# A change to a kernel

A Trainium2 kernel in raw Bass. Each change is traced through the code before it is run; then its result is given, and at the end why.

## The inputs

From the reference program:

~~~python
D_MODEL = 1024
BATCH = 1
SEQ = 2048
DEPTH = 1
N_MIXERS = 4
EPS = 1e-6
Q_BLOCK = 128
CHUNK = 64
ML_HEADS = 8
ML_DV = D_MODEL // ML_HEADS
ML_DQK = D_MODEL // (2 * ML_HEADS)
SB_HEADS = 16
SB_DH = D_MODEL // SB_HEADS
FX_HEADS = 16
FX_DH = D_MODEL // FX_HEADS
GLA_HEADS = 4
GLA_DK = D_MODEL // (2 * GLA_HEADS)
GLA_DV = D_MODEL // GLA_HEADS
GLA_RANK = 16
GLA_TAU = 16.0
D_FF = ((8 * D_MODEL + 3 * 256 - 1) // (3 * 256)) * 256
ML_IN = 2 * ML_HEADS * ML_DQK + 2 * ML_HEADS * ML_DV + 2 * ML_HEADS
SB_IN = 3 * SB_HEADS * SB_DH
FX_IN = 4 * FX_HEADS * FX_DH + FX_HEADS
GLA_IN = 2 * GLA_HEADS * GLA_DK + 2 * GLA_HEADS * GLA_DV + GLA_RANK
kernel_name = 'hybrid_mlstm_stickbreak_fox_gla_trunk'
_drawn_inputs = setup_inputs
def setup_inputs(seed: int = 0) -> dict:
    key = jax.random.key(seed)
    keys = jax.random.split(key, 26)
    f32 = jnp.float32
    def nrm(i, shape, scale):
        return jax.random.normal(keys[i], shape, f32) * scale
    n_ml = len(range(0, DEPTH, N_MIXERS))
    n_sb = len(range(1, DEPTH, N_MIXERS))
    n_fx = len(range(2, DEPTH, N_MIXERS))
    n_gla = len(range(3, DEPTH, N_MIXERS))
    d = D_MODEL
    ml_b_if = jnp.concatenate([
        jnp.broadcast_to(nrm(10, (n_ml, ML_HEADS), 0.1), (n_ml, ML_HEADS)),
        jnp.linspace(3.0, 6.0, ML_HEADS, dtype=f32)[None, :] + nrm(11, (n_ml, ML_HEADS), 0.1)], axis=-1)
    return {
        'x': nrm(0, (BATCH, SEQ, d), 1.0),
        'mix_norm_g': 1.0 + nrm(1, (DEPTH, d), 0.05),
        'ffn_norm_g': 1.0 + nrm(2, (DEPTH, d), 0.05),
        'ffn_w_gate': nrm(3, (DEPTH, d, D_FF), d ** -0.5),
        'ffn_w_up': nrm(4, (DEPTH, d, D_FF), d ** -0.5),
        'ffn_w_down': nrm(5, (DEPTH, D_FF, d), D_FF ** -0.5),
        'ml_w_in': nrm(6, (n_ml, d, ML_IN), d ** -0.5),
        'ml_b_if': ml_b_if,
        'ml_norm_g': 1.0 + nrm(7, (n_ml, ML_HEADS * ML_DV), 0.05),
        'ml_w_out': nrm(8, (n_ml, ML_HEADS * ML_DV, d), (ML_HEADS * ML_DV) ** -0.5),
        'sb_w_in': nrm(9, (n_sb, d, SB_IN), d ** -0.5),
        'sb_w_out': nrm(12, (n_sb, SB_HEADS * SB_DH, d), (SB_HEADS * SB_DH) ** -0.5),
        'fx_w_in': nrm(13, (n_fx, d, FX_IN), d ** -0.5),
        'fx_b_f': jnp.linspace(2.0, 5.0, FX_HEADS, dtype=f32)[None, :] + nrm(14, (n_fx, FX_HEADS), 0.1),
        'fx_q_norm_g': 1.0 + nrm(15, (n_fx, FX_DH), 0.05),
        'fx_k_norm_g': 1.0 + nrm(16, (n_fx, FX_DH), 0.05),
        'fx_w_out': nrm(17, (n_fx, FX_HEADS * FX_DH, d), (FX_HEADS * FX_DH) ** -0.5),
        'gla_w_in': nrm(18, (n_gla, d, GLA_IN), d ** -0.5),
        'gla_w_gate_up': nrm(19, (n_gla, GLA_RANK, GLA_HEADS * GLA_DK), GLA_RANK ** -0.5),
        'gla_b_gate': nrm(20, (n_gla, GLA_HEADS * GLA_DK), 0.1),
        'gla_norm_g': 1.0 + nrm(21, (n_gla, GLA_HEADS * GLA_DV), 0.05),
        'gla_w_out': nrm(22, (n_gla, GLA_HEADS * GLA_DV, d), (GLA_HEADS * GLA_DV) ** -0.5),
    }
def setup_inputs(seed=0):
    import zlib
    import numpy as np
    out = dict(_drawn_inputs(seed))
    spreads = {}
    factors = {}
    for name, (base, spread) in spreads.items():
        noise = np.random.default_rng([zlib.crc32(name.encode()), seed]).standard_normal(out[name].shape)
        drawn = base * np.exp(spread * noise) if base else spread * noise
        out[name] = jnp.asarray(drawn.astype(out[name].dtype))
    for name, factor in factors.items():
        out[name] = (out[name] * factor).astype(out[name].dtype)
    return out
~~~

## The kernel

This version passes the check below. Parts that the changes do not touch are left out, as marked.

~~~python
from contextlib import ExitStack
import concourse.bass as bass
from concourse import mybir
F32 = mybir.dt.float32
F32R = mybir.dt.float32r
BF16 = mybir.dt.bfloat16
ALU = mybir.AluOpType
ACT = mybir.ActivationFunctionType
AX_X = mybir.AxisListType.X
P = 128
D = 1024
SEQ = 2048
# ... lines 13 to 21 left out
NB = 512
# ... lines 23 to 31 left out
PG = BLOCKS // 2
PU = 7 * PG
# ... lines 34 to 87 left out
def out_at(h, c, jj):
    return h * 16 + OUT_ORDER.index((c, jj)) + 1
def made_of(i, part=0):
    return i if i < 4 else 4 + 3 * (i - 4) + part
def mlstm_layer(nc, x, mix_norm_g, ffn_norm_g, w_gate, w_up, w_down, w_in, b_if, norm_g, w_out, out):
# ... lines 93 to 95 left out
    w_out_k = w_out[0].rearrange("(k p) n -> p k n", p=P)
# ... lines 97 to 99 left out
    with ExitStack() as ctx:
        def sem(name):
            return ctx.enter_context(nc.semaphore(name))
# ... lines 103 to 115 left out
        KB = 1024
# ... lines 117 to 158 left out
        wo = [[place(f"wo{jj}_{part}", r_u + 16 * KB * jj + 32 * KB * part, [P, KD, NB], F32R) for part in range(2)]
              for jj in range(2)]
        wo_raw = [place(f"wo_raw{s}", at, [P, 4, NB], F32) for s, at in enumerate((r_b, r_v + 24 * KB))]
# ... lines 162 to 171 left out
        g_in = [place(f"g_in{i}", r_b + 2 * KB * i, [P, NB], F32) for i in range(4)]
        def blocks(name, *runs):
            ats = [at + 2 * KB * i for at, n in runs for i in range(n)]
            return [place(f"{name}_{n}", at, [P, NB], F32) for n, at in enumerate(ats)]
        down = {"B11": blocks("b11", (r_u, 4), (r_u + 32 * KB, 4), (r_u + 8 * KB, 3)),
                "B22": blocks("b22", (r_u + 14 * KB, 1), (r_u + 40 * KB, 4), (r_u + 16 * KB, 4), (r_u + 48 * KB, 2)),
                "B12": blocks("b12", (r_c, 11)),
                "B21": blocks("b21", (r_u + 52 * KB, 2), (r_u + 24 * KB, 4), (r_u + 56 * KB, 4), (r_c + 22 * KB, 1))}
        state = small("state", [P, 4, VW])
        colt = small("colt", [P, TILES, 72])
        ident = small("ident", [P, P])
        mask = small("mask", [P, P])
        negb = [place("negb0", r_a, [P, HEADS, P], F32), small("negb1", [P, HEADS, P])]
        not_first = small("not_first", [HEADS, NB], BF16)
        if_raw = small("if_raw", [P, KD, 2 * HEADS])
        bias = small("bias", [P, 1])
        head_g = small("head_g", [P, HEADS])
        m_end = small("m_end", [HEADS, 1])
        m_prev = small("m_prev", [HEADS, TILES])
        nm_end = small("nm_end", [HEADS, TILES])
        nv = small("nv", [P, 2, 8])
        eps = small("eps", [P, 1])
        junk_at = region(2 * KB)
        junk = place("junk", junk_at, [P, D], BF16)
        hv = small("hv", [P, 10, HEADS])
        assert top[0] <= nc.sbuf_usable_end, (top[0], nc.sbuf_usable_end)
        t2_home = [place(f"t2_home{p}", r_v + 4 * p * KB, [P, NB], F32) for p in range(1, 4)]
        t2_first = [t_rows0[1]] + [place(f"t2_first{i}", r_u + at * KB, [P, NB], F32) for i, at in
                                   enumerate((22, 48, 50))]
        t2_second = [place(f"t2_second{i}", r_q + (16 + 2 * i) * KB, [P, NB], F32) for i in range(4)]
        ps = ctx.enter_context(nc.psum_tensor("ps", [P, 8, NB], F32))
        ops_hbm = nc.dram_tensor("ops_hbm", [HALVES, 7, GROUPS, P, NB], F32, kind="Internal").ap()
        h_hbm = nc.dram_tensor("h_hbm", [SEQ // P, P, D], F32, kind="Internal").ap()
        rows_hbm = nc.dram_tensor("rows_hbm", [HALVES, 2, TILES, HEADS * P], F32, kind="Internal").ap()
        proj_hbm = nc.dram_tensor("proj_hbm", [HALVES, 3, TILES, P, 8, P], F32, kind="Internal").ap()
        def banks(b, n=1):
            return ps[:, b:b + n, :].rearrange("p b n -> p (b n)")
        EPS_SET, IDENT_SET, CONST_SET = 1, 3, 9
        x_loaded = [sem(f"x_loaded{s}") for s in range(8)]
        gain_loaded = sem("gain_loaded")
        if_loaded = sem("if_loaded")
        first_loaded = [sem(f"first_loaded{s}") for s in range(2)]
        raw_loaded = [sem(f"raw_loaded{s}") for s in range(2)]
        raw_v_loaded = {kind: sem(f"raw_v_loaded_{kind}") for kind in ("B11", "B21", "B12", "B22")}
        rows_stored = sem("rows_stored")
        negb_loaded = [sem(f"negb_loaded{s}") for s in range(2)]
        wq_loaded = [sem(f"wq_loaded{s}") for s in range(2)]
# ... lines 219 to 224 stand in the diff
        g_loaded = [sem(f"g_loaded{i}") for i in range(4)]
        p_stored = [sem(f"p_stored{s}") for s in range(2)]
        p_last_stored = sem("p_last_stored")
        p_first_stored = sem("p_first_stored")
        v_stored = sem("v_stored")
        ops_stored = [sem(f"ops_stored{b}") for b in range(2)]
        h_stored = [sem(f"h_stored{i}") for i in range(TILES)]
        res_loaded = [sem(f"res_loaded{s}") for s in range(4)]
        bias_loaded = sem("bias_loaded")
        out_stored = sem("out_stored")
        last_stored = sem("last_stored")
        const_pool = sem("const_pool")
        prep_done = sem("prep_done")
        ones_set = sem("ones_set")
        pool_passed = sem("pool_passed")
        dve_passed = sem("dve_passed")
        ssq_done = sem("ssq_done")
        var_done = sem("var_done")
        lnv_done = sem("lnv_done")
        rstd0_done = sem("rstd0_done")
        rstd_step = sem("rstd_step")
        xn_done = sem("xn_done")
        t_made = sem("t_made")
        t_made_pool = sem("t_made_pool")
        turned = sem("turned")
        op_hi_done = sem("op_hi_done")
        op_lo_done = sem("op_lo_done")
        if_hi_done = sem("if_hi_done")
        if_lo_done = sem("if_lo_done")
        if_done = sem("if_done")
        p_summed = sem("p_summed")
        p_hi_done = sem("p_hi_done")
        p_lo_done = sem("p_lo_done")
        p_fed = sem("p_fed")
        p_act = sem("p_act")
        p_dve = sem("p_dve")
        o_step = sem("o_step")
        o_gated = sem("o_gated")
        gate_dve = sem("gate_dve")
        gate_act = sem("gate_act")
        colt_turned = sem("colt_turned")
        colt_kept = sem("colt_kept")
        darg_done = sem("darg_done")
        k_turned = sem("k_turned")
        dmat_done = sem("dmat_done")
        qw_done = sem("qw_done")
        kw_done = sem("kw_done")
# ... lines 272 to 407 left out
        def _(sp):
# ... lines 409 to 427 left out
            for h in range(HALVES):
# ... lines 429 to 453 left out
                for g in range(2, 4):
                    sp.wait_ge(p_lo_done, h * PU + unit_at(g - 2, 6) + 1)
                    load_raw(g)
                sp.wait_ge(turned, st * OP_UNITS + OP_UNITS)
                load_raw_v("B11")
                sp.wait_ge(p_lo_done, h * PU + unit_at(2, 6) + 1)
                load_raw_v("B21")
                sp.wait_ge(p_lo_done, h * PU + unit_at(3, 6) + 1)
                load_raw_v("B12")
                sp.wait_ge(rows_stored, h * 64 + 64)
                sp.wait_ge(gate_act, (2 * h + 2) * 5)
                sp.wait_ge(gate_dve, (2 * h + 2) * 12)
                load_raw_v("B22")
                sp.wait_ge(p_lo_done, h * PU + V_FIRST + 4 * FEED.index("P7") + 4)
                load_raw(9)
                sp.wait_ge(p_lo_done, h * PU + V_FIRST + 4 * FEED.index("P3") + 4)
                load_raw(8)
                for g in range(10, PG):
                    sp.wait_ge(p_lo_done, h * PU + unit_at(g - 2, 6) + 1)
                    load_raw(g)
                def load_qkc(c):
                    if c >= 2:
                        sp.wait_ge(qw_done, h * 8 + c - 1)
                        sp.wait_ge(s_done, h * 8 + c - 1)
                        sp.wait_ge(k_turned, h * 8 + c - 1)
                    sp.dma_start(qkc[c % 2][:, :, :], proj_hbm[h, 0, c]).then_inc(qkc_loaded[c % 2], 16)
                def load_negb(c):
                    s = c % 2
                    if c >= 2:
                        sp.wait_ge(dmat_done, h * 64 + 8 * (c - 1))
                    sp.dma_start(negb[s][:, :, :].rearrange("p i t -> p (i t)"),
                                 rows_hbm[h, 0, c:c + 1, :].partition_broadcast(P)).then_inc(negb_loaded[s], 16)
                def load_wq(c):
                    s = c % 2
                    if c >= 2:
                        sp.wait_ge(qw_done, h * 8 + c - 1)
                        sp.wait_ge(state_done, h * 32 + 4 * (c - 1))
                    for a in range(2):
                        rows = rows_hbm[h, 1, c, :].rearrange("(g a n) -> a g n", a=2, n=P)
                        sp.dma_start(wq[s][64 * a:64 * a + 64, :, :], rows[a].partition_broadcast(64))\
                            .then_inc(wq_loaded[s], 16)
                def load_v(c):
                    if c == 0:
                        sp.wait_ge(p_stored[0], h * 256 + 256)
                    elif c == 1:
                        sp.wait_ge(p_first_stored, h * 16 + 16)
                    else:
                        sp.wait_ge(n_done, h * 8 + c - 1)
                    sp.dma_start(v1[c % 2][:, :, 0:DV], proj_hbm[h, 1, c]).then_inc(v_loaded[c % 2], 16)
                def load_og(c):
# ... lines 504 to 514 stand in the diff
                load_wo(0, 1)
                sp.wait_ge(p_lo_done, h * PU + unit_at(10, 6) + 1)
                load_wo(0, 0)
                sp.wait_ge(p_stored[0], h * 256 + 128)
                sp.wait_ge(p_stored[1], h * 224 + 128)
                sp.wait_ge(v_stored, h * 64 + 64)
# ... lines 521 to 535 stand in the diff
                load_wo(1, 1)
                load_qkc(3)
                load_negb(3)
                load_og(2)
                load_wq(3)
                load_v(3)
                sp.wait_ge(colt_turned, h + 1)
                sp.dma_start(gain2[:, :], ffn_norm_g[0:1, :].partition_broadcast(P)).then_inc(gain_loaded, 16)
                load_og(3)
                sp.wait_ge(p_last_stored, h * 16 + 16)
                for c in range(4, TILES):
                    load_qkc(c)
                    load_negb(c)
                    load_wq(c)
                    load_v(c)
                    load_og(c)
                sp.wait_ge(wolo_done, h * 16 + 16)
                load_feed(0, 0, 0)
                load_feed(0, 0, 1)
                sp.wait_ge(outp_done, out_at(h, 5, 1))
                load_feed(0, 1, 0)
                load_feed(0, 1, 1)
                with sp.Fori(1, GROUPS) as n:
                    for f in range(2):
                        for s in range(2):
                            sp.wait_ge(w_lo_done, h * NF + n * 14 + (11 + 2 * f + s - 14))
                            load_feed(n, f, s)
                def load_down(i):
                    kind, a, b, _ = DOWN_LOADS[i]
                    cols_ = slice(NB, 2 * NB) if kind[2] == "2" else slice(0, NB)
                    for n in range(a, b):
                        sp.dma_start(down[kind][n][:, :], w_down_k[2 * n + (kind[1] == "2"), :, cols_])\
                            .then_inc(down_loaded[i], 16)
                def load_g(e):
                    if e >= 4:
                        sp.wait_ge(ea_lo_done, past(h * NE + e - 3))
                    sp.dma_start(g_in[e % 4][:, :], ops_hbm[h, STORED.index(DRAIN[e // GROUPS]), e % GROUPS])\
                        .then_inc(g_loaded[e % 4], 16)
                for i, (_, _, _, after) in enumerate(DOWN_LOADS):
                    if i in LOAD_AT:
                        continue
                    sp.wait_ge(fed, h * NF + (NF - 14 + after))
                    load_down(i)
                    if i == 1:
                        sp.wait_ge(w_lo_done, h * NF + (NF - 2))
                        sp.wait_ge(ops_stored[0], h * 672 + 560)
                        sp.wait_ge(ops_stored[1], h * 560 + 448)
                        for e in range(4):
# ... lines 584 to 609 left out
        def _(pool):
# ... lines 611 to 637 left out
            for h in range(HALVES):
                st = 2 * h
                if h:
                    pool.wait_ge(p_lo_done, h * PU + 2)
# ... lines 642 to 689 left out
                for g in (*Q_GROUPS, *O_GROUPS):
# ... lines 691 to 699 left out
                    if g in O_GROUPS:
# ... lines 701 to 714 left out
                        if g == PG - 1:
                            pool.wait_ge(p_fed, h * PU + PU - 1)
# ... lines 717 to 728 left out
                pool.wait_ge(p_fed, h * PU + PU)
# ... lines 730 to 776 left out
        def _(act):
# ... lines 778 to 795 left out
            def proj_hi(h, n):
                if is_value(n):
# ... lines 798 to 803 left out
                    act.wait_ge(p_fed, h * PU + n - PRING + 1)
# ... lines 805 to 809 left out
                elif q in (0, 1, 6):
# ... lines 811 to 813 left out
                if n >= PRING:
                    act.wait_ge(p_fed, h * PU + n - PRING + 1)
# ... lines 816 to 821 left out
            for h in range(HALVES):
# ... lines 823 to 844 left out
                def set_free(g):
                    if g in (8, 9):
                        act.wait_ge(v_stored, h * 64 + (32 if g == 8 else 64))
                    elif g >= 2:
# ... lines 849 to 851 left out
                def keep_unit(g, q):
                    k = pkept[g % 2]
                    x_bank, v_bank = bank_of(g), bank_of(g) + 1
                    if q in (0, 2, 3, 6):
                        act.wait_ge(p_fed, h * PU + unit_at(g, q) + 1)
# ... lines 857 to 865 left out
                    elif q == 6:
                        nc.scalar.copy(k[3][:, :], banks(x_bank)).then_inc(p_act, 1)
                def keep_value(n, i):
                    kind, _ = value_unit(n)
                    s = {"P1": 0, "P6": 1, "P5": 0, "P4": 1}[kind]
                    if i == 0:
                        act.wait_ge(p_fed, h * PU + n + 1)
# ... lines 873 to 909 left out
                else:
                    act.wait_ge(drained, past(h * NE - 2))
                    proj_hi(h, 0)
                    proj_hi(h, 1)
                    act.wait_ge(drained, past(h * NE - 1))
                    proj_hi(h, 2)
                    proj_hi(h, 3)
                    act.wait_ge(drained, past(h * NE))
                    act.wait_ge(p_lo_done, h * PU + 4)
                    op_hi(st, 4)
                    act.wait_ge(out_stored, h * 96)
                    op_hi(st, 5)
                    keep_first(0, 0)
                    op_hi(st, 6)
                    split_if()
                    keep_first(1, 0)
                op_hi(st, 7)
                op_hi(st, 8)
                proj_hi(h, 4)
                if h:
                    act.wait_ge(t_made_pool, st * 8 + 8)
                op_hi(st, 9)
                act.wait_ge(xn_done, st * TILES + TILES)
                proj_hi(h, 5)
                op_hi(st, 10)
                keep_first(0, 2)
                op_hi(st, 11)
                op_hi(st, 12)
                keep_first(1, 2)
                proj_hi(h, 6)
                op_hi(st, 13)
                proj_hi(h, 7)
                gate_part(0, 0)
                op_hi(st, 14)
                op_hi(st, 15)
                def sigmoid(g, i, k):
                    step = h * 28 + 7 * (g - 8) + 2 * i - (1 if g == PG - 1 and i == 3 else 0)
                    tile = pkept[g % 2][k][:, :]
                    if k != 3:
                        act.wait_ge(p_dve, dve_at(h, g, {0: 1, 2: 2, 1: 3}[k]))
                        nc.scalar.activation(tile, tile, ACT.Exp, scale=-1.0).then_inc(o_step, 1)
                        act.wait_ge(o_step, step + 1)
                        nc.scalar.activation(tile, tile, ACT.Ln, bias=1.0).then_inc(o_step, 1)
                        act.wait_ge(o_step, step + 2)
                    else:
                        act.wait_ge(p_act, act_at(h, g, 4))
                        nc.scalar.activation(tile, tile, ACT.Ln, bias=1.0).then_inc(o_step, 1)
                        act.wait_ge(o_step, step + 1)
# ... lines 958 to 965 stand in the diff
                def decay_matrix(c, first=0, last_=HEADS):
                    act.wait_ge(darg_done, h * 8 + c + 1)
                    for i in range(first, last_):
                        nc.scalar.activation(dmat[:, i, :], negb[c % 2][:, i, :], ACT.Exp, bias=colt[:, c, i:i + 1])\
                            .then_inc(dmat_done, 1)
                for n in range(2, PU):
                    g, q = unit_of(n)
                    if (g, q) == (PG - 1, 5):
                        continue
                    keeps = is_value(n) and value_unit(n)[0] in ("P1", "P6", "P5", "P4") and value_unit(n)[1] == 3
                    if n == 5:
                        keep_unit(*unit_of(6))
                    if n > 6 and not is_value(n):
                        keep_unit(g, q)
                    if keeps:
                        keep_value(n, 0)
                    if n + PRING < PU:
                        proj_hi(h, n + PRING)
                    if keeps:
                        keep_value(n, 1)
                    if g == PG - 1:
                        if q == 1:
                            for k in range(4):
                                split_out(0, k)
                        if q == 2:
                            split_out(0, 4)
                            split_out(0, 5)
                        if q == 3:
                            split_out(0, 6)
                            split_out(0, 7)
                        if q == 4:
                            act.wait_ge(colt_kept, h + 1)
                            decay_matrix(0)
                            sigmoid(g, 1, 2)
                            split_out(1, 0)
                            split_out(1, 1)
                        if q == 6:
                            sigmoid(g, 2, 3)
                    if g in O_GROUPS:
                        if q == 2:
                            sigmoid(g, 0, 0)
                        if g < PG - 1 and q == 5:
                            sigmoid(g, 1, 2)
                        if g < PG - 1 and q == 6:
                            sigmoid(g, 2, 1)
                            sigmoid(g, 3, 3)
                    for t in range(2):
# ... lines 1013 to 1071 left out
                def feed_hi(n, q):
# ... lines 1073 to 1075 left out
                    elif q >= 12:
# ... lines 1077 to 1130 left out
                def feed_kept(n, q, b, is_second):
# ... lines 1132 to 1142 left out
                    if q == 0:
                        if b == 0:
                            act.wait_ge(ops_stored[0], h * 672 + n * 56)
                        elif not is_second:
# ... lines 1147 to 1165 left out
                def feed_group(n, b, is_second=False):
                    last = isinstance(n, int) and n == GROUPS - 1
                    for q in range(14):
# ... lines 1169 to 1173 left out
                        elif not last:
                            feed_hi(n + 1, q - RING)
                        elif q >= 10 and q < 13:
# ... lines 1177 to 1188 left out
        def _(dve):
# ... lines 1190 to 1225 left out
            def proj_lo(h, n):
                dve.wait_ge(p_hi_done, h * PU + n + 1)
# ... lines 1228 to 1238 left out
            def value_sums(h, step, k):
                b11, b21, b12, b22 = [raw_v[kind][:, k, :] for kind in ("B11", "B21", "B12", "B22")]
                at, lo = sum_at(h, 4, 0), h * PU + V_FIRST + k + 1
# ... lines 1242 to 1255 left out
            def proj_sums(h, g, step):
                w = raw[g % 2]
                lower, upper, first, second = slice(0, 4), slice(4, 8), slice(0, P), slice(P, 2 * P)
                if step == 0:
# ... lines 1260 to 1262 left out
                    if g >= 2:
                        dve.wait_ge(p_lo_done, h * PU + unit_at(g, 0) + 1)
# ... lines 1265 to 1267 left out
                if step == 1:
                    if g >= 2:
                        dve.wait_ge(p_lo_done, h * PU + unit_at(g, 1) + 1)
# ... lines 1271 to 1273 left out
                if step == 2:
                    dve.wait_ge(p_lo_done, h * PU + unit_at(g, 3) + 1)
# ... lines 1276 to 1292 left out
            for h in range(HALVES):
# ... lines 1294 to 1362 left out
                def add_unit(g, q):
# ... lines 1364 to 1366 left out
                    dve.wait_ge(p_fed, h * PU + unit_at(g, q) + 1)
                    dve.wait_ge(p_act, act_at(h, g, after))
                    nc.vector.tensor_tensor(k[kept_][:, :], banks(bank), k[kept_][:, :], ALU.add).then_inc(p_dve, 1)
                def add_value(n, i):
                    kind, _ = value_unit(n)
                    s = {"P2": 0, "P7": 0, "P3": 1}[kind]
                    dve.wait_ge(p_fed, h * PU + n + 1)
# ... lines 1374 to 1443 left out
                def split_out(jj, k):
                    dve.wait_ge(wohi_done, h * 16 + 8 * jj + k + 1)
                    nc.vector.scalar_tensor_tensor(out=wo[jj][1][:, k, :], in0=wo_raw[k // 4][:, k % 4, :],
                                                   scalar=head_g[:, k:k + 1], in1=wo[jj][0][:, k, :].bitcast(F32),
# ... lines 1448 to 1453 left out
                for n in range(2, PU):
# ... lines 1455 to 1460 left out
                    if n + PRING < PU:
# ... lines 1462 to 1496 left out
                def weigh_queries(c):
                    dve.wait_ge(wq_loaded[c % 2], h * 128 + 32 * (c // 2) + 32)
                    dve.wait_ge(qkc_loaded[c % 2], h * 64 + 16 * (c // 2) + 16)
                    nc.vector.tensor_tensor(qw_of(c)[:, :, :], wq[c % 2][:, :, :], qkc[c % 2][:, 0:4, :], ALU.mult)\
                        .then_inc(qw_done, 1)
# ... lines 1502 to 1535 left out
                    nc.vector.scalar_tensor_tensor(out=hv[:, 0, :], in0=num[:, :, DV], scalar=-1.0,
                                                   in1=colt[:, c, 64:64 + HEADS], op0=ALU.mult, op1=ALU.max)\
                        .then_inc(post_step, 1)
                    dve.wait_ge(post_step, p0 + 1)
                    nc.vector.tensor_tensor(hv[:, 0, :], hv[:, 0, :], num[:, :, DV], ALU.max).then_inc(post_step, 1)
                    dve.wait_ge(post_step, p0 + 2)
                    nc.vector.reciprocal(hv[:, 1, :], hv[:, 0, :]).then_inc(post_step, 1)
                    dve.wait_ge(sq_done, h * 8 + c + 1)
                    nc.vector.tensor_reduce(hv[:, 2, :], hrow[:, :, :], AX_X, ALU.add).then_inc(post_step, 1)
                    dve.wait_ge(post_step, p0 + 4)
                    nc.vector.tensor_tensor(hv[:, 3, :], hv[:, 1, :], hv[:, 1, :], ALU.mult).then_inc(post_step, 1)
                    dve.wait_ge(post_step, p0 + 5)
                    nc.vector.tensor_tensor(hv[:, 4, :], hv[:, 3, :], hv[:, 2, :], ALU.mult).then_inc(post_step, 1)
                    dve.wait_ge(post_step, p0 + 6)
                    nc.vector.tensor_scalar(hv[:, 5, :], hv[:, 4, :], 1.0 / DV, EPS, ALU.mult, ALU.add)\
                        .then_inc(post_step, 1)
                def head_scale_b(c):
                    p0 = h * 88 + c * 11
                    dve.wait_ge(hrs_done, h * 8 + c + 1)
                    nc.vector.tensor_tensor(hv[:, 8, :], hv[:, 7, :], hv[:, 7, :], ALU.mult).then_inc(post_step, 1)
                    dve.wait_ge(post_step, p0 + 8)
                    nc.vector.scalar_tensor_tensor(out=hv[:, 9, :], in0=hv[:, 8, :], scalar=-0.5, in1=hv[:, 5, :],
                                                   op0=ALU.mult, op1=ALU.mult).then_inc(post_step, 1)
                    dve.wait_ge(post_step, p0 + 9)
                    nc.vector.scalar_tensor_tensor(out=hv[:, 8, :], in0=hv[:, 9, :], scalar=1.5, in1=hv[:, 7, :],
                                                   op0=ALU.add, op1=ALU.mult).then_inc(post_step, 1)
                    dve.wait_ge(post_step, p0 + 10)
                    nc.vector.tensor_tensor(hv[:, 0, :], hv[:, 8, :], hv[:, 1, :], ALU.mult).then_inc(post_step, 1)
                    dve.wait_ge(post_step, p0 + 11)
                    nc.vector.tensor_tensor(hrow[:, :, :], num[:, :, 0:DV],
                                            hv[:, 0, :].unsqueeze(2).broadcast_to([P, HEADS, DV]), ALU.mult)\
                        .then_inc(h_done, 1)
                def add_out(c, jj):
                    dve.wait_ge(res_loaded[c // 2], h * 32 + 16)
                    dve.wait_ge(outp_done, out_at(h, c, jj))
                    now = slice(jj * NB, jj * NB + NB)
                    nc.vector.tensor_tensor(res[:, c, now], banks(jj), res[:, c, now], ALU.add).then_inc(res_added, 1)
                def norm2_rows(i):
                    if i == 0:
                        dve.wait_ge(gain_loaded, h * 32 + 32)
                        dve.sem_inc(dve_passed, 1)
                    if i < 6:
                        dve.wait_ge(h_stored[i], h * 16 + 16)
                    norm_rows((st + 1) * TILES + i, res[:, i, :], gain2[:, :], rows_of(st + 1, i)[:, :] if i >= 6
                              else res[:, i, :])
                for c in range(TILES):
                    if c == 0 or c >= 3:
# ... lines 1583 to 1588 stand in the diff
                        split_out(1, 1)
                        weigh_keys(1)
                        weigh_queries(1)
                        mask_rows(2)
# ... lines 1593 to 1598 stand in the diff
                    if c:
                        hg_low(c - 1)
                    if 2 <= c < TILES - 1:
                        mask_rows(c + 1)
                    update_state(c)
                    head_scale_a(c)
                    if c == 0:
                        add_unit(PG - 1, 5)
                    if c == 1:
                        split_out(1, 2)
                    if c == 2:
                        split_out(1, 4)
# ... lines 1611 to 1619 stand in the diff
                            split_out(1, k)
                def feed_sums(n, q):
                    s = q % 2
                    f0, f1 = raw_f[0][s], raw_f[1][s]
                    lower, upper = slice(0, 4), slice(4, 8)
                    at = h * (8 * GROUPS) + n * 8
                    if q in (2, 3):
                        dve.wait_ge(raw_f_loaded[1][s], h * (16 * GROUPS) + n * 16 + 16)
                        nc.vector.tensor_tensor(f1[:, lower, :], f1[:, lower, :], f1[:, upper, :], ALU.add)\
                            .then_inc(w_summed, 1)
                        dve.wait_ge(w_lo_done, h * NF + n * 14 + (s + 1))
                        dve.wait_ge(w_summed, at + 2 * s + 1)
                        nc.vector.tensor_tensor(f0[:, lower, :], f1[:, lower, :], f0[:, lower, :], ALU.subtract)\
                            .then_inc(w_summed, 1)
                    if q in (4, 5):
                        dve.wait_ge(w_lo_done, h * NF + n * 14 + (s + 3))
                        dve.wait_ge(w_summed, at + 2 * s + 2)
                        nc.vector.tensor_tensor(f0[:, upper, :], f0[:, upper, :], f0[:, lower, :], ALU.subtract)\
                            .then_inc(w_summed, 1)
                    if q in (6, 7):
                        dve.wait_ge(w_lo_done, h * NF + n * 14 + (q + 1))
                        nc.vector.tensor_tensor(f1[:, lower, :], f1[:, upper, :], f0[:, lower, :], ALU.subtract)\
                            .then_inc(w_summed, 1)
                def feed_low(n, q):
                    s, slot = q % 2, q % RING
                    dve.wait_ge(w_hi_done, h * NF + n * 14 + q + 1)
                    nc.vector.tensor_tensor(four(ring[slot][:, 1, :]), feed_source(q, s),
                                            four(ring[slot][:, 0, :].bitcast(F32)), ALU.subtract).then_inc(w_lo_done, 1)
                def feed_lo(n, q):
                    feed_low(n, q)
                    feed_sums(n, q)
                feed_low(0, 0)
                feed_low(0, 1)
                feed_low(0, 2)
                add_out(5, 1)
                gate_heads(7)
                sum_early(st + 1, 0)
                hg_low(7)
                norm2_rows(5)
                add_out(6, 1)
                sum_early(st + 1, 1)
                norm2_rows(6)
                op_lo(st + 1, 0)
                op_lo(st + 1, 1)
                add_out(7, 0)
                op_lo(st + 1, 2)
                op_lo(st + 1, 3)
                add_out(7, 1)
# ... lines 1668 to 1758 left out
                def feed_group(n, b, is_second=False):
                    last = isinstance(n, int) and n == GROUPS - 1
                    for q in range(14):
# ... lines 1762 to 1766 left out
                        elif not last:
                            feed_lo(n + 1, q - RING)
                        elif q >= 10 and q < 13:
# ... lines 1770 to 1785 left out
        def _(pe):
# ... lines 1787 to 1797 left out
            def turn_unit(stage, n):
# ... lines 1799 to 1802 left out
                elif n >= 4:
                    pe.wait_ge(op_lo_done, at + n - 2)
                elif stage % 2 and n == 3:
                    pe.wait_ge(op_lo_done, at + 1)
                elif stage == 2 and n >= 2:
# ... lines 1808 to 1822 left out
                elif part == "B":
# ... lines 1824 to 1841 left out
            for h in range(HALVES):
                st = 2 * h
                def project_values(n):
                    kind, k = value_unit(n)
                    kept, added_ = act_at(h, 4, 0), dve_at(h, 4, 0)
                    pe.wait_ge(p_lo_done, h * PU + n + 1)
# ... lines 1848 to 1875 left out
                def project(n, k0=0, k1=4):
                    g, q = unit_of(n)
                    kind = FEED[q]
                    bank = bank_of(g) + (0 if kind in ON_X else 1)
                    if k0 == 0:
                        pe.wait_ge(p_lo_done, h * PU + n + 1)
                    if kind == "P1" and g == 3:
                        pe.wait_ge(p_act, act_at(h, 0, 4))
                    if kind == "P2" and g == 3:
                        pe.wait_ge(p_dve, dve_at(h, 0, 3))
                    if kind == "P1" and g in (8, 9):
                        pe.wait_ge(p_dve, dve_at(h, 7, 3))
                    if kind == "P1" and g in (10, 11):
                        pe.wait_ge(p_act, act_at(h, 7, 4))
                    if kind == "P6":
                        pe.wait_ge(p_act, act_at(h, g, 1))
                    if kind == "P5":
                        pe.wait_ge(p_dve, dve_at(h, g, 1))
                    if kind == "P7":
                        pe.wait_ge(p_act, act_at(h, g, 2))
                    if kind == "P3":
                        pe.wait_ge(p_act, act_at(h, g, 3))
                    if kind == "P4":
                        pe.wait_ge(p_dve, dve_at(h, g, 2))
                    fresh = kind in ("P1", "P2", "P5")
                    w = pring[n % PRING]
                    for k in range(k0, k1):
                        now = slice(k * P, k * P + P)
                        pe.matmul(banks(bank), w[:, 0, now], moved(kind, 1, k), start=(fresh and k == 0), stop=False,
                                  skip_group_check=True)
                        pe.matmul(banks(bank), w[:, 0, now], moved(kind, 0, k), start=False, stop=False,
                                  skip_group_check=True)
                        last = pe.matmul(banks(bank), w[:, 1, now], moved(kind, 0, k), start=False, stop=(k == 3),
                                         skip_group_check=True)
                    if k1 == 4:
                        last.then_inc(p_fed, 1)
# ... lines 1912 to 1929 left out
                project(0, 0, 2)
# ... lines 1931 to 1933 left out
                project(0, 2, 4)
# ... lines 1935 to 1937 left out
                project(1, 0, 2)
                turn_unit(st, 6 if h else 4)
                project(1, 2, 4)
                if h == 0:
                    turn_unit(st, 5)
                project(2, 0, 2)
                if h == 0:
                    turn_unit(st, 6)
                project(2, 2, 4)
                if h:
                    turn_unit(st, 7)
                project(3, 0, 2)
                project(3, 2, 4)
# ... lines 1951 to 1963 left out
                project(4, 0, 2)
                turn_unit(st, 10)
                project(4, 2, 4)
                turn_unit(st, 11)
                project(5, 0, 2)
                turn_unit(st, 12)
                project(5, 2, 4)
# ... lines 1971 to 2001 left out
                for n in range(6, PU - 2):
# ... lines 2003 to 2006 left out
                    else:
                        project(n)
                    if n == PU - 3:
# ... lines 2010 to 2014 left out
                            last = pe.transpose(ps[:, 6 + c // 4, (c % 4) * P:(c % 4) * P + P], cols[:, tile_cols(c)],
                                                ident[:, :])
                        last.then_inc(colt_turned, 1)
                def state_sums(c):
                    pe.wait_ge(v_loaded[c % 2], h * 64 + 16 * (c // 2) + 16)
                    pe.wait_ge(ones_set, h * 2 + (1 if c == 0 else 2))
                    pe.wait_ge(kw_done, h * 8 + c + 1)
                    if c == 1:
                        pe.wait_ge(state_done, h * 32 + 4)
                        pe.wait_ge(num_kept, h * 16 + 2)
                    for g in range(4):
                        for a in range(2):
                            pe.matmul(ps[64 * a:64 * a + 64, 2 + g // 2, (g % 2) * VW:(g % 2) * VW + VW],
                                      kw_of(c)[:, 2 * g + a, :], v1[c % 2][:, 2 * g + a, :], start=(g % 2 == 0), stop=True,
                                      skip_group_check=True)
                def home(g, a):
                    return ps[:, 6 + a, g * VW:g * VW + VW] if g < 3 else ps[:, 2 + a, 2 * VW:3 * VW]
                def outputs_of_state(c):
                    pe.wait_ge(qw_done, h * 8 + c + 1)
                    if c != 1:
                        pe.wait_ge(sd_done, h * 8 + c + 1)
                    for g in range(4):
                        for a in range(2):
                            r = slice(64 * a, 64 * a + 64)
                            pe.matmul(home(g, a), qw_of(c)[r, g, :], state[r, g, :], start=(g == 0), stop=False,
                                      skip_group_check=True)
                def outputs(c):
                    pe.wait_ge(sd_done, h * 8 + c + 1)
                    for g in range(4):
                        for a in range(2):
                            last = pe.matmul(home(g, a), dmat[:, 2 * g + a, :], v1[c % 2][:, 2 * g + a, :],
                                             start=False, stop=True, skip_group_check=True)
                    last.then_inc(n_done, 1)
                def turn_heads(c):
                    pe.wait_ge(h_done, h * 8 + c + 1)
                    if c:
                        pe.wait_ge(hg_done, hg_at(h, c - 1))
                    for i in range(HEADS):
                        last = pe.transpose(ps[:, 4 + i // 4, (i % 4) * P:(i % 4) * P + P], hrow[:, i, :],
                                            ident[:, :])
                    last.then_inc(h_turned, 1)
                def out_tile(c, jj, k0, k1):
                    pe.wait_ge(hglo_done, hg_at(h, c, k1 // 4 - 1))
                    if k0 == 0:
                        if c:
                            pe.wait_ge(res_added, out_at(h, c - 1, jj))
                    pe.wait_ge(wolo_done, h * 16 + 8 * jj + (4 if k1 <= 4 else 8))
                    last = three_passes(banks(jj), [(hg_hi[c % 3][:, k, :], hg_lo[c % 3][:, k, :], wo[jj][0][:, k, :],
# ... lines 2063 to 2071 stand in the diff
                outputs(0)
                project(PU - 1, 0, 2)
                scores(1)
                project(PU - 1, 2, 4)
                state_sums(1)
                outputs_of_state(1)
                pe.wait_ge(p_act, h * 4 * PG + 4 * PG)
                pe.wait_ge(p_dve, h * 3 * PG + 3 * PG)
                for c in range(1, TILES):
                    if c > 1:
                        scores(c)
                        turn_keys(c)
                    if c >= 3:
                        out_tile(c - 3, 1, 0, 4)
                    turn_heads(c - 1)
                    if c >= 3:
                        out_tile(c - 3, 1, 4, KD)
                    if c > 1:
                        state_sums(c)
                        outputs_of_state(c)
                    outputs(c)
                    if c == 1:
                        out_tile(0, 0, 0, 4)
                        out_tile(0, 0, 4, KD)
                    else:
                        out_tile(c - 1, 0, 0, KD)
                out_tile(5, 1, 0, KD)
                turn_heads(7)
                pe.wait_ge(state_done, h * 32 + 32)
                pe.wait_ge(num_kept, h * 16 + 16)
                turn_unit(st + 1, 0)
                turn_unit(st + 1, 1)
                out_tile(6, 1, 0, KD)
                pe.wait_ge(hg_done, hg_at(h, 7))
                turn_unit(st + 1, 2)
                out_tile(7, 0, 0, KD)
                out_tile(7, 1, 0, 4)
                turn_unit(st + 1, 3)
                out_tile(7, 1, 4, KD)
                turn_unit(st + 1, 4)
                def feed(n, q, b, k0=0, k1=4):
                    kind, s, slot = FEED[q // 2], q % 2, q % RING
                    bank = (2 if b == 0 else 4) + s if kind in ON_X else (0 if b == 0 else 6) + s
                    if k0 == 0:
                        pe.wait_ge(w_lo_done, h * NF + n * 14 + q + 1)
                    act_at = h * (10 * GROUPS) + n * 10
                    at = h * (14 * GROUPS) + n * 14
# ... lines 2119 to 2129 left out
                    for k in range(k0, k1):
# ... lines 2131 to 2136 left out
                    if k1 == 4:
# ... lines 2138 to 2214 left out
~~~

## The check

Each version is built for the chip and then run in the instruction-level simulator with its race detector on. The run must end, and the outputs must be finite and agree with the reference within bounds. A version can fail by a data race, a semaphore race, a deadlock, NaN or inf, wrong values, a read of memory that it has not written, or a refusal by the build. The simulator fills memory that was never written with NaN and refuses most reads of bytes that still belong to an earlier tile. The race detector takes semaphore waits and drains, with what follows from them, as order. Queue order serves between TensorE's matmuls and transposes, except in the row-tile case below; on another engine it does not order a compute instruction's write after an earlier compute instruction's read, whatever the distance. It also counts as data races, when nothing orders them, two engines on one PSUM bank and 32-partition quadrant, reads included; two matmuls from different row tiles of one tiling mode into one bank and quadrant; and two Pool instructions in which different Q7 cores both read or both write the same 16 partitions, the cores being counted from each operand's start partition. A wait on an engine's compute instruction covers its earlier compute instructions. Most reads of SBUF or PSUM bytes last written under another tensor's name are refused, padding included.

## Change 1, to the kernel above

~~~diff
--- before.py
+++ after.py
@@ -219,6 +219,7 @@
         qkc_loaded = [sem(f"qkc_loaded{s}") for s in range(2)]
         og_loaded = [sem(f"og_loaded{s}") for s in range(2)]
         v_loaded = [sem(f"v_loaded{s}") for s in range(2)]
+        wo_two_loaded = sem("wo_two_loaded")
         wo_loaded = [sem(f"wo_loaded{s}") for s in range(2)]
         raw_f_loaded = [[sem(f"raw_f_loaded{f}{s}") for s in range(2)] for f in range(2)]
         down_loaded = [sem(f"down_loaded{i}") for i in range(len(DOWN_LOADS))]
@@ -504,11 +505,11 @@
                     if c >= 2:
                         sp.wait_ge(hglo_done, hg_at(h, c - 2))
                     sp.dma_start(og[c % 2][:, :, :], proj_hbm[h, 2, c]).then_inc(og_loaded[c % 2], 16)
-                def load_wo(jj, s):
+                def load_wo(jj, s, k0=0, k1=4):
                     if jj:
                         sp.wait_ge(wolo_done, h * 16 + 4 * s + 4)
-                    sp.dma_start(wo_raw[s][:, :, :], w_out_k[:, 4 * s:4 * s + 4, NB * jj:NB * jj + NB])\
-                        .then_inc(wo_loaded[s], 16)
+                    sp.dma_start(wo_raw[s][:, k0:k1, :], w_out_k[:, 4 * s + k0:4 * s + k1, NB * jj:NB * jj + NB])\
+                        .then_inc(wo_two_loaded if k1 == 2 else wo_loaded[s], 16)
                 for c in range(2):
                     load_negb(c)
                     load_wq(c)
@@ -521,15 +522,16 @@
                 sp.wait_ge(p_fed, h * PU + unit_at(11, 2) + 1)
                 load_qkc(0)
                 load_v(0)
-                load_wo(1, 0)
+                load_wo(1, 0, 0, 2)
                 sp.wait_ge(p_fed, h * PU + unit_at(11, 4) + 1)
                 load_qkc(1)
+                load_wo(1, 0, 2, 4)
                 load_negb(2)
                 load_v(1)
-                load_qkc(2)
                 sp.wait_ge(p_stored[1], h * 224 + 224)
                 sp.wait_ge(p_first_stored, h * 16 + 16)
                 load_og(0)
+                load_qkc(2)
                 load_wq(2)
                 load_og(1)
                 load_v(2)
@@ -958,8 +960,11 @@
                     nc.scalar.activation(tile, tile, ACT.Exp, scale=-1.0).then_inc(o_gated, 1)
                 def split_out(jj, k):
                     s = k // 4
+                    if (jj, k) == (1, 0):
+                        act.wait_ge(wo_two_loaded, h * 16 + 16)
+                    elif k % 4 == 0 or (jj, k) == (1, 2):
+                        act.wait_ge(wo_loaded[s], h * 32 + 16 * (jj + 1))
                     if k % 4 == 0:
-                        act.wait_ge(wo_loaded[s], h * 32 + 16 * (jj + 1))
                         act.wait_ge(p_fed, h * PU + unit_at(PG - 1, (0, 1, 3, 5)[2 * jj + s]) + 1)
                     nc.scalar.activation(wo[jj][0][:, k, :], wo_raw[s][:, k % 4, :], ACT.Copy,
                                          scale=head_g[:, k:k + 1]).then_inc(wohi_done, 1)
@@ -1583,6 +1588,8 @@
                         weigh_queries(c)
                     if c != 1:
                         weigh_keys(c)
+                    if c == 2:
+                        weigh_queries(2)
                     weigh_scores(c)
                     if c == 0:
                         split_out(1, 0)
@@ -1593,6 +1600,7 @@
                     if c:
                         gate_heads(c - 1)
                     if c == 2:
+                        add_out(0, 0)
                         split_out(1, 3)
                     if c >= 3:
                         add_out(c - 3, 1)
@@ -1611,9 +1619,7 @@
                     head_scale_b(c)
                     if c >= 3:
                         norm2_rows(c - 3)
-                    if c == 1:
-                        weigh_queries(2)
-                    if c:
+                    if c >= 2:
                         add_out(c - 1, 0)
                     if c == 2:
                         for k in range(5, 8):
@@ -2063,9 +2069,8 @@
                                                      wo[jj][1][:, k, :]) for k in range(k0, k1)], k0 == 0, k1 == KD)
                     if k1 == KD:
                         last.then_inc(outp_done, 1)
-                project(PU - 2, 0, 2)
                 scores(0)
-                project(PU - 2, 2, 4)
+                project(PU - 2)
                 state_sums(0)
                 turn_keys(1)
                 outputs_of_state(0)
~~~

### Trace

1. The hunks in order.
 - New semaphore `wo_two_loaded`.
 - `load_wo` takes `k0, k1`. A `k1 == 2` piece signals `wo_two_loaded`, any other piece `wo_loaded[s]`. The buffer is `wo_raw[s]`.
 - On SP, `load_wo(1, 0)` becomes blocks 0:2 and then, after `load_qkc(1)`, blocks 2:4. `load_qkc(2)` moves behind the `p_stored[1]` and `p_first_stored` waits and `load_og(0)`.
 - On ScalarE, `split_out` waits differently for (1,0) and (1,2).
 - On VectorE, `weigh_queries(2)` moves from the end of trip 1 to after `weigh_keys(2)` in trip 2.
 - On VectorE, `add_out(0, 0)` moves from the end of trip 1 to after `gate_heads(1)` in trip 2, and the tail call becomes `if c >= 2`.
 - On TensorE, `scores(0)` runs before the whole of `project(PU - 2)` instead of between its halves.

2. Load counts, half h. `wo_two_loaded` gains 16 per half, so the wait `h * 16 + 16` is exact. `wo_loaded[0]` gains 16 from `load_wo(0, 0)` and 16 from blocks 2:4, 32 in all. The wait `h * 32 + 16 * (jj + 1)` asks for 16 with jj=0 and 32 with jj=1. `wo_loaded[1]` still gains 32 from two whole loads with `k1 = 4`. Every count is met only by the full set of increments.

3. Can increments of different loads fill one wait? The Trainium skill on DMA warns that two transfers in flight on one semaphore can meet a wait early. The second `wo_loaded[0]` load waits on `wolo_done >= h*16+4`. That comes after VectorE's `split_out(0, 0..3)`, which waited on `wohi_done`, which ScalarE raised after waiting for the first 16. The two are never in flight together. The pieces 0:2 and 2:4 may be in flight together, but on different semaphores. In half 1, the `wo_two_loaded` load comes behind `wolo_done` of half 1, long after half 0's wait. No semaphore race here.

4. Who orders the reads of `wo_raw[0]`? Blocks 0 and 1 are read by `split_out(1, 0)` after `wo_two_loaded`, and by (1,1) behind it on the same queue. Block 2 is read after `elif ... (jj, k) == (1, 2)` waits for 32, and block 3 follows. For (1,4), `k % 4 == 0` waits `wo_loaded[1]`. For jj=0, k=0 and k=4 wait as before. ScalarE's calls for (1,2) and later lie in unprinted lines; the function itself places the wait at k=2 when they run in ascending order. VectorE's low part waits `wohi_done` at k+1, so it inherits the load. The DMA into blocks 2:4 and the reads of 0:2 touch disjoint bytes. For the overwrite, both pieces wait `wolo_done` on the four low splits of jj=0, and each of those followed its high split.

5. Can ScalarE hang on the second piece? It is issued after `p_fed` reaches `unit_at(11, 4) + 1`, which is the unit PU-3 that ends TensorE's loop. In the printed code ScalarE at q=4 calls only (1,0) and (1,1), needing the first piece, issued after unit (11,2). The following `load_negb(2)` needs `decay_matrix(0)`, which precedes `split_out(1, 0)`. No cycle appears.

6. `load_qkc(2)` waits `qw_done`, `s_done`, `k_turned` at 1. It now stands behind `p_stored[1]` at 224 and `p_first_stored`. Do those need chunk 2? Before the change `load_wq(2)` stood behind the same waits, and `weigh_queries(2)` needed it at the end of VectorE's trip 1, ahead of all of its trip 2. Hence they already completed without VectorE's trip 2. TensorE's last projections precede `for c in range(1, TILES)`, so trip 2's `scores(2)` does not feed them either. `load_og(0)` has no wait at c=0. Its buffer `qkc[0]` is guarded by the three waits, which still stand.

7. `weigh_queries(2)` asks `wq_loaded[0] >= h*128+64` and `qkc_loaded[0] >= h*64+32`. `load_wq(2)` needs `qw_done` 1 and `state_done` 4, both of trip 0. The increments of `qw_done` remain 0, 1, 2, 3. TensorE's `outputs_of_state(2)` waits for 3 and stands after `scores(2)`, `turn_keys(2)`, `turn_heads(1)` and `state_sums(2)`. `weigh_keys(2)` can depend only on TensorE work ahead of that. The later `load_qkc(4)` and `load_wq(4)` wait `qw_done` 3, so the inputs cannot be overwritten first. Writing `qw_of(2)` later only puts it after more of TensorE's earlier reads. This move closes.

8. `add_out(0, 0)`: is the `res_added` order kept? Before, the order was (0,0) at trip 1, (1,0) at trip 2, then (0,1), (2,0) at trip 3. Now (0,0) and (1,0) both fall in trip 2, then (0,1), (2,0). For c=7 the tail is (6,0). The sequence is identical, so each `out_at` value names the same addition.

9. Does that move make a cycle? `out_tile(0, 0)` ends TensorE's trip 1 and needs `hg_low(0)`, made in VectorE's trip 1. In trip 2 TensorE reaches `out_tile(1, 0)` last, and it waits `res_added` of (0,0). Before `add_out(0, 0)` VectorE runs `weigh_scores(2)` and `gate_heads(1)`; the latter needs `turn_heads(1)`, which is earlier on TensorE. A hazard would arise if `turn_keys(2)` used bank 0, for then the unread result would be lost or waited for. Its body is unprinted. `state_sums` in banks 2 and 3 waits `state_done` and `num_kept` only at c=1, and `outputs_of_state` in banks 6 and 7 waits `sd_done`. This suggests that for c>1 the scores and turned keys lie in 6, 7 and 2, 3. `turn_heads` takes 4 and 5. No printed line writes bank 0 before `out_tile(1, 0)`, whose wait guards it.

10. `scores(0)` before `project(PU - 2)`: what wait left its front? The dropped predecessors are `p_lo_done` at PU-1 and the kind wait of unit (11,6). The first half raised no semaphore, so nothing can have been waiting for it. The earlier units of group 11 already waited on `act_at(h, 11, 1)` and `dve_at(h, 11, 1)`, which cover group 10's drains as counts run cumulatively. `outputs_of_state(0)` waits `sd_done`, consistent with scores in 6 and 7, the banks of the `colt` turn. The guard that puts the scores behind the `colt` copy in those banks is likely in the left-out lines. The unit accumulates into group 11's bank, whose flags are unchanged: `start` depends on k=0 and a fresh kind, `stop` on k=3. Undivided, it adds the same twelve matmuls in order.

11. Ranking. No fault was found. The riskiest new access is ScalarE's read of `wo_raw[0]` block 2, closed by `elif k % 4 == 0 or (jj, k) == (1, 2)`. Next is the delayed drain of bank 0, held by the `res_added` wait in `out_tile`. What remains is the unprinted bodies of `scores`, `turn_keys` and ScalarE's later split calls. The forecast is a pass.

Verdict before the run: it passes the check (chance of passing: 88 in 100).

### Result

The version passed the check.

## Why change 1 passed

A near version failed with a semaphore race:

~~~text
SemaphoreRace: Activation (I-2512) waits for semaphore $129 wo_loaded0 >= 32, which can be met by SP (I-282) (incremented it to 32) and also by SP (I-286) (incremented it to 48): on hardware the wait may pass after either.
~~~

From that version to this one:

~~~diff
--- before.py
+++ after.py
@@ -220,4 +220,5 @@
         og_loaded = [sem(f"og_loaded{s}") for s in range(2)]
         v_loaded = [sem(f"v_loaded{s}") for s in range(2)]
+        wo_two_loaded = sem("wo_two_loaded")
         wo_loaded = [sem(f"wo_loaded{s}") for s in range(2)]
         raw_f_loaded = [[sem(f"raw_f_loaded{f}{s}") for s in range(2)] for f in range(2)]
@@ -509,5 +510,5 @@
                         sp.wait_ge(wolo_done, h * 16 + 4 * s + 4)
                     sp.dma_start(wo_raw[s][:, k0:k1, :], w_out_k[:, 4 * s + k0:4 * s + k1, NB * jj:NB * jj + NB])\
-                        .then_inc(wo_loaded[s], 16)
+                        .then_inc(wo_two_loaded if k1 == 2 else wo_loaded[s], 16)
                 for c in range(2):
                     load_negb(c)
@@ -960,8 +961,9 @@
                 def split_out(jj, k):
                     s = k // 4
-                    if (jj, k) == (1, 2):
-                        act.wait_ge(wo_loaded[s], h * 48 + 48)
+                    if (jj, k) == (1, 0):
+                        act.wait_ge(wo_two_loaded, h * 16 + 16)
+                    elif k % 4 == 0 or (jj, k) == (1, 2):
+                        act.wait_ge(wo_loaded[s], h * 32 + 16 * (jj + 1))
                     if k % 4 == 0:
-                        act.wait_ge(wo_loaded[s], h * (32 if s else 48) + 16 * (jj + 1))
                         act.wait_ge(p_fed, h * PU + unit_at(PG - 1, (0, 1, 3, 5)[2 * jj + s]) + 1)
                     nc.scalar.activation(wo[jj][0][:, k, :], wo_raw[s][:, k % 4, :], ACT.Copy,
~~~

The place most likely to break is `load_wo(1, 0)` split into two DMAs that can be in flight together, with a ScalarE wait for the first alone. The line that keeps it right is `.then_inc(wo_two_loaded if k1 == 2 else wo_loaded[s], 16)`: blocks 0:2 have their own semaphore.

The near version raised `wo_loaded[s]` for both pieces. In half 0, jj=0 made it 16, blocks 0:2 made it 32 and blocks 2:4 made it 48. Its `split_out(1, 0)` waited for `h * (32 if s else 48) + 16 * (jj + 1)`, which is 32. The message gives that wait, met by I-282 (to 32) and by I-286 (to 48), likely the two pieces. Nothing made the second piece wait for ScalarE's first wait or for the first piece's increment.

Now `wo_loaded[0]` gains 32 a half. Its second load waits `wolo_done`, so it follows the consumed first load, and (1,0) waits, of the load semaphores, only for `wo_two_loaded` at `h * 16 + 16`.

The rule comes from the message: a wait may not be meetable by either of two unordered increments. The Trainium skill on DMA agrees: transfers in flight that share a semaphore can pass a wait before the earlier one has landed. Harm from the near version on a chip is thus possible, but it was not run there.

The trace in hindsight. The forecast was right. Steps 2 to 4 decided it: step 3 asked the very question on which the near version failed, and the counts recount as 16 for `wo_two_loaded` and 32 for each `wo_loaded[s]` per half.

Step 6 is false as written in one place: "`load_og(0)` has no wait at c=0. Its buffer `qkc[0]`". `load_og(0)` writes `og[0]`; `qkc[0]` belongs to `load_qkc(2)`, whose three waits do stand. Step 9 is incomplete where it puts `outputs_of_state` in banks 6 and 7: `home` sends g=3 to `ps[:, 2 + a, 2 * VW:3 * VW]`, so it writes banks 2 and 3 as well. Bank 0 is still not among them.

Steps 9 and 10 rested on left-out bodies: the banks of `scores` and `turn_keys`, the waits in `gate_heads`, and the order in `FEED`. Step 4 assumed ascending order for ScalarE's unprinted split calls. The pass settles those doubts for the simulator only.

To carry over. When one load is split into two DMAs and a consumer waits for the first piece alone, check whether the second's increment can come without being ordered after that wait or after the first piece's increment; if so, the pieces need separate semaphores or an order between them, and every count on the old one must be recomputed.
